# A change to a kernel

A Trainium2 kernel in raw Bass. Each change is traced through the code before it is run; then its result is given, and at the end why.

## The inputs

From the reference program:

~~~python
D_MODEL = 1024
BATCH = 1
SEQ = 512
DEPTH = 2
D_FF = 2816
EPS = 1e-6
ROPE_THETA = 10000.0
Q_BLOCK = 128
N_BRANCH = 3
SB_HEADS = 8
SB_HD = 64
MLA_HEADS = 8
MLA_NOPE = 64
MLA_ROPE = 32
MLA_V = 64
MLA_Q_LORA = 256
MLA_KV_LORA = 128
NSA_HEADS = 8
NSA_GROUPS = 2
NSA_REP = NSA_HEADS // NSA_GROUPS
NSA_HD = 64
CMP_LEN = 32
CMP_STRIDE = 16
CMP_HIDDEN = 128
SLC_LEN = 64
SLC_TOPK = 16
SLC_Q_CHUNK = 64
WIN = 512
FORCE_SCORE = 1e3
NEG_INF = -1e30
SB_W = SB_HEADS * SB_HD
NSA_KV_W = NSA_GROUPS * NSA_HD
IN_SIZES = (SB_W, SB_W, SB_W,
            MLA_Q_LORA, MLA_KV_LORA, MLA_ROPE,
            NSA_HEADS * NSA_HD,
            NSA_KV_W, NSA_KV_W, NSA_KV_W, NSA_KV_W, NSA_KV_W, NSA_KV_W,
            N_BRANCH * NSA_HEADS,
            N_BRANCH * D_MODEL)
N_IN = sum(IN_SIZES)
DEPTH_2 = 1
D_MIX = D_MODEL
GDN_HEADS = 4
GDN_DK = 128
GDN_DV = 128
MLSTM_HEADS = 4
MLSTM_DK = 128
MLSTM_DV = 128
N_DIR = 2
CONV_K = 5
CHUNK = 64
PEER_HEADS = 8
PEER_NKEYS = 128
def setup_inputs(seed=0):
    out = dict(first_inputs(seed))
    for name, value in second_inputs(seed + 1).items():
        if name != "x":
            out[name + "_2"] = value
    return out
def setup_inputs(seed=0):
    import zlib
    import numpy as np
    out = dict(_drawn_inputs(seed))
    spreads = {}
    factors = {'mla_q_norm': 4.257,
     'mla_kv_norm': 3.027,
     'mla_qk_gain_q': 4.301,
     'mla_qk_gain_k': 4.314,
     'nsa_q_gain': 4.6,
     'nsa_k_gain': 4.614,
     'gdn_norm_g_2': 17.104,
     'mlstm_i_bias_2': 31.639,
     'mlstm_norm_g_2': 21.248,
     'norm2_g_2': 9.908,
     'normf_g_2': 7.479}
    for name, (base, spread) in spreads.items():
        noise = np.random.default_rng([zlib.crc32(name.encode()), seed]).standard_normal(out[name].shape)
        drawn = base * np.exp(spread * noise) if base else spread * noise
        out[name] = __import__('jax').numpy.asarray(drawn.astype(out[name].dtype))
    for name, factor in factors.items():
        out[name] = (out[name] * factor).astype(out[name].dtype)
    return out
~~~

## The kernel

This version passes the check below. Parts that the changes do not touch are left out, as marked.

~~~python
from contextlib import ExitStack
import concourse.bass as bass
import numpy as np
from concourse import mybir
F32 = mybir.dt.float32
BF16 = mybir.dt.bfloat16
F32R = mybir.dt.float32r
U32 = mybir.dt.uint32
ALU = mybir.AluOpType
ACT = mybir.ActivationFunctionType
AX = mybir.AxisListType
P = 128
SEQ = 512
TB = SEQ // P
# ... lines 15 to 628 left out
                qk_out(n)
                if n - 1 + QK_SLOTS < QK_STEPS:
                    split_qk(n - 1 + QK_SLOTS)
                if n == 1:
                    split_tok(1)
            for step in range(TOK_STEPS):
                tok_copy(step)
                if step + SLOTS < TOK_STEPS:
                    split_tok(step + SLOTS)
                if step == 1:
                    latents()
                elif step == 2:
                    query_scales()
                    dve.wait_ge(tables_ready, 1)
                    queries(0)
                    queries(1)
                elif step == 3:
                    window_scales()
                    queries(2)
                elif step == 4:
                    queries(3)
        @block.gpsimd
        def _(pool):
            link = chained(pool, pool_chain)
            halves = lambda x: x.rearrange("p t (two c) -> p t two c", two=2)
            def times_gain(to, table, gain, turned):
                c = gain.shape[1]
                if not turned:
                    return nc.gpsimd.tensor_tensor(to, table, spread(gain, TB), ALU.mult)
                gain = gain.rearrange("p (one two c) -> p one two c", one=1, two=2)[:, :, ::-1, :].broadcast_to([P, TB, 2, c // 2])
                return nc.gpsimd.tensor_tensor(halves(to), halves(table), gain, ALU.mult)
            pool.wait_ge(gains_loaded, 48)
            for i in range(QK_SLOTS):
                pool.wait_ge(qk_done[i], QK_STEPS // QK_SLOTS)
            for i in range(2):
                for n, table in enumerate((m.nsa_cos, m.nsa_sin)):
                    times_gain(nsa_table[:, i, n], table, nsa_gain[:, i * HD:(i + 1) * HD], n == 1)
            of_rope = m.small[:, 32 + HD:32 + QK_MLA]
            for n, table in enumerate((m.mla_cos, m.mla_sin)):
                last = times_gain(m.mla_table[:, n], table, of_rope, n == 1)
            last.then_inc(tables_ready, 1)
            columns_in(pool, 0)
            columns_in(pool, 1)
            rope, half_turn, other = m.k_rope, turn_k[:, 0, :, 0:ROPE], turn_k[:, 1, :, 0:ROPE]
            link(nc.gpsimd.tensor_tensor(rope, kr, spread(m.small[:, 32 + QK_MLA + HD:32 + 2 * QK_MLA], TB), ALU.mult))
            link(nc.gpsimd.tensor_tensor(half_turn, rope, m.mla_cos, ALU.mult))
            link(nc.gpsimd.tensor_tensor(halves(other), halves(rope)[:, :, ::-1, :], halves(m.mla_sin), ALU.mult))
            link(nc.gpsimd.tensor_tensor(rope, half_turn, other, ALU.add))
            for i, name in enumerate(("sk", "wk")):
                pool.wait_ge(scales_ready, i + 1)
                x = tok(m, name).rearrange("p t (g c) -> p t g c", g=GROUPS)
                at_ = HEADS + i * GROUPS
                scale = sums[:, :, at_:at_ + GROUPS].rearrange("p t (g one) -> p t g one", one=1).broadcast_to([P, TB, GROUPS, HD])
                link(nc.gpsimd.tensor_tensor(x, x, scale, ALU.mult))
                for g in range(GROUPS):
                    k = x[:, :, g, :]
                    link(nc.gpsimd.tensor_tensor(turn_k[:, 0], k, nsa_table[:, 1, 0], ALU.mult))
                    link(nc.gpsimd.tensor_tensor(halves(turn_k[:, 1]), halves(k)[:, :, ::-1, :], halves(nsa_table[:, 1, 1]), ALU.mult))
                    link(nc.gpsimd.tensor_tensor(k, turn_k[:, 0], turn_k[:, 1], ALU.add))
def swapped(ap, heads, width):
    return ap.rearrange("p h (two c) -> p h two c", two=2)[:, :, ::-1, :]
def spread(ap, heads):
    return ap.rearrange("p (one c) -> p one c", one=1).broadcast_to([ap.shape[0], heads, ap.shape[1]])
def per_head(ap, width):
    return ap.rearrange("p (h one) -> p h one", one=1).broadcast_to([ap.shape[0], ap.shape[1], width])
def mla_prepare(core, m):
    nc = core.nc
    NQ, NKV = HEADS * QK_MLA, HEADS * 2 * HD
    w_uq = m.w_uq.rearrange("p (k c) -> p k c", k=2)
    latent_t = m.late[:, 0:1536].rearrange("p (k t) -> p k t", k=3)
    q_tok, k_tok = ([m.w[:, 8192 + (2 * i + j) * NQ:8192 + (2 * i + j + 1) * NQ] for i in range(2)] for j in range(2))
    by_head = lambda x: x.rearrange("p (h c) -> p h c", h=HEADS)
    key_scales = [m.small[:, 240 + 8 * i:248 + 8 * i] for i in range(2)]
    squares = [m.z[:, 2048 + i * 1280:2048 + (i + 1) * 1280] for i in range(2)]
    turn = m.z[:, 4608:4608 + 2 * HEADS * ROPE].rearrange("p (n h c) -> p n h c", n=2, h=HEADS)
    head_sums = m.small[:, 8:24]
    gains = m.small[:, 24:27]
    head_gain = m.small[0:QK_MLA, 27:29]
    turned, latent_copied, up_done, up_copied, squared, root_in, rooted = (
        core.sem(f"mla_{n}") for n in ("latent_turned", "latent_copied", "up_done", "up_copied", "squared", "root_in", "rooted"))
# ... lines 709 to 714 stand in the diff
        def _(sp):
            core.zero_past(sp)
        @block.tensor
        def _(pe):
            for c in range(3):
                for t in range(TB):
                    last = nc.tensor.transpose(m.bank[:, 4 + c, t * P:(t + 1) * P], m.latent[:, t, c * P:(c + 1) * P], m.ident[:])
                last.then_inc(turned, 1)
            def up(t):
                if t >= 1:
                    pe.wait_ge(up_copied, t)
                tokens = slice(t * P, (t + 1) * P)
                if t == 0:
                    pe.wait_ge(latent_copied, 2)
                for i in range(2):
                    for k in range(2):
                        nc.tensor.matmul(m.bank[:, i, 0:384], latent_t[:, k, tokens], w_uq[:, k, i * 384:(i + 1) * 384],
                                         start=k == 0, stop=k == 1)
                if t == 0:
                    pe.wait_ge(latent_copied, 3)
                for i in range(2):
                    last = nc.tensor.matmul(m.bank[:, 2 + i, :], latent_t[:, 2, tokens], m.w_ukv[:, i * 512:(i + 1) * 512],
                                            start=True, stop=True)
                last.then_inc(up_done, 1)
            up(0)
            for t in range(TB):
                if t + 1 < TB:
# ... lines 742 to 747 stand in the diff
                    for j in range(4):
                        h = (i % 2) * 4 + j
                        last = nc.tensor.transpose(m.bank[0:QK_MLA, 4 + i, j * P:(j + 1) * P],
                                                   src[:, h * QK_MLA:(h + 1) * QK_MLA], m.ident[:])
                    last.then_inc(heads_turned, 1)
        @block.scalar
        def _(act):
            for c in range(3):
                act.wait_ge(turned, c + 1)
                nc.scalar.activation(latent_t[:, c, :], m.bank[:, 4 + c, :], ACT.Copy, scale=gains[:, c:c + 1]).then_inc(latent_copied, 1)
            def copy_heads(t):
                for i, to in enumerate((m.mla_q, m.mla_q, m.mla_k, m.mla_k)):
                    act.wait_ge(heads_turned, 4 * t + i + 1)
                    h0 = (i % 2) * 4
                    nc.scalar.activation(to[:, h0:h0 + 4, t * P:(t + 1) * P], m.bank[0:QK_MLA, 4 + i, :].rearrange("p (h t) -> p h t", h=4),
                                         ACT.Copy, scale=head_gain[:, i // 2:i // 2 + 1]).then_inc(heads_copied, 1)
            for t in range(TB):
                act.wait_ge(up_done, t + 1)
                if t >= 2:
                    act.wait_ge(heads_turned, 4 * (t - 1))
                q, k = by_head(q_tok[t % 2]), by_head(k_tok[t % 2])
                nc.scalar.copy(q.rearrange("p (b h) c -> p b h c", b=2), m.bank[:, 0:2, 0:384].rearrange("p b (h c) -> p b h c", h=4))
                nc.scalar.copy(k[:, :, 0:HD], kv_of(0))
                nc.scalar.copy(m.mla_v[:, t, :].rearrange("p (h c) -> p h c", h=HEADS), kv_of(1)).then_inc(up_copied, 1)
                act.wait_ge(up_copied, t + 1)
                nc.scalar.activation(squares[t % 2][:, 0:NQ], q_tok[t % 2], ACT.Square)
                nc.scalar.activation(by_head(squares[t % 2][:, NQ:]), k[:, :, 0:HD], ACT.Square).then_inc(squared, 1)
                act.wait_ge(root_in, t + 1)
                nc.scalar.activation(head_sums, head_sums, ACT.Sqrt).then_inc(rooted, 1)
                if t >= 1:
                    copy_heads(t - 1)
            copy_heads(TB - 1)
        @block.vector
        def _(dve):
            link = chained(dve, dve_chain)
            for t in range(TB):
                q = by_head(q_tok[t % 2])
                dve.wait_ge(squared, t + 1)
                nc.vector.tensor_reduce(head_sums[:, 0:8], by_head(squares[t % 2][:, 0:NQ]), AX.X, ALU.add)
                link(nc.vector.tensor_reduce(head_sums[:, 8:16], by_head(squares[t % 2][:, NQ:]), AX.X, ALU.add))
                link(nc.vector.tensor_scalar(head_sums[:, 8:16], head_sums[:, 8:16], m.kr_sums[:, t:t + 1], None, ALU.add))
                nc.vector.tensor_scalar(head_sums, head_sums, 1.0 / QK_MLA, EPS, ALU.mult, ALU.add).then_inc(root_in, 1)
                dve.wait_ge(rooted, t + 1)
                link(nc.vector.reciprocal(head_sums, head_sums))
                if t >= 2:
                    dve.wait_ge(k_ready, t - 1)
                nc.vector.tensor_copy(key_scales[t % 2], head_sums[:, 8:16]).then_inc(key_scale, 1)
                link(nc.vector.tensor_scalar(head_sums[:, 0:8], head_sums[:, 0:8], QK_MLA ** -0.5, None, ALU.mult))
                link(nc.vector.tensor_tensor(q, q, per_head(head_sums[:, 0:8], QK_MLA), ALU.mult))
                x = q[:, :, HD:QK_MLA]
                link(nc.vector.tensor_tensor(turn[:, 0], x, spread(m.mla_table[:, 0, t, :], HEADS), ALU.mult))
                link(nc.vector.tensor_tensor(turn[:, 1].rearrange("p h (two c) -> p h two c", two=2), swapped(x, HEADS, ROPE),
                                             spread(m.mla_table[:, 1, t, :], HEADS).rearrange("p h (two c) -> p h two c", two=2), ALU.mult))
                nc.vector.tensor_tensor(x, turn[:, 0], turn[:, 1], ALU.add).then_inc(q_ready, 1)
                dve.wait_ge(q_ready, t + 1)
        @block.gpsimd
        def _(pool):
            for t in range(TB):
                k = by_head(k_tok[t % 2])
                pool.wait_ge(key_scale, t + 1)
                nc.gpsimd.tensor_tensor(k[:, :, 0:HD], k[:, :, 0:HD], per_head(key_scales[t % 2], HD), ALU.mult)
                nc.gpsimd.tensor_tensor(k[:, :, HD:QK_MLA], spread(m.k_rope[:, t, :], HEADS), per_head(key_scales[t % 2], ROPE), ALU.mult)\
                    .then_inc(k_ready, 1)
def attention(core, m, name, q_of, branches, mask, out, stick=False, extra=None, fetched=None, input_gain=None):
    nc = core.nc
    PAIRED = HEADS // 2
    units = [(b, j, n) for b in range(TB) for j in range(PAIRED) for n in range(len(branches))]
    UNITS = len(units)
    RING, WIDE = 3, 2
    TURN = 3 if stick else 2
    PRODUCT = TURN + 1
    SBANK, TBANK, OBANK = 0, 4, 6
    probs, turned_p = m.probs, m.turned_p
    score_done, max_done, exp_done, ready = (core.sem(f"{name}_{n}") for n in ("score_done", "max_done", "exp_done", "ready"))
    p_turned, p_copied_act, p_copied_dve = (core.sem(f"{name}_{n}") for n in ("p_turned", "p_copied_act", "p_copied_dve"))
    pv_done, o_copied, chain, x_hi_ready, first_loaded = (
        core.sem(f"{name}_{n}") for n in ("pv_done", "o_copied", "chain", "x_hi_ready", "first_loaded"))
    x_hi, x_lo = merge_input(m)
    def keys_at(n):
        return (units[n][0] + 1) * P
# ... lines 828 to 831 left out
    with nc.Block() as block:
# ... lines 833 to 840 left out
        def _(pe):
# ... lines 842 to 852 left out
            def turn(n):
# ... lines 854 to 858 left out
                for e in range(2):
                    for kb in range(b + 1):
                        last = nc.tensor.transpose(m.bank[:, TBANK + e, kb * P:(kb + 1) * P], probs[:, n % RING, e, kb * P:(kb + 1) * P],
                                                   m.ident[:])
# ... lines 863 to 961 left out
            if stick:
                link(nc.vector.memset(m.ones_row[:], 1.0))
                link(nc.vector.memset(m.left.rearrange("p n e k -> p (n e k)"), 1.0))
            for n in range(UNITS + TURN):
                if not stick and n < UNITS:
                    top(n)
                if 0 <= n - 1 < UNITS:
                    (left_over if stick else scale)(n - 1)
                if 0 <= n - TURN < UNITS:
                    copy_turned(n - TURN)
                if input_gain is not None and n < UNITS and n % TB == 2:
                    k = n // TB
                    dve.wait_ge(x_hi_ready, k + 1)
                    nc.vector.scalar_tensor_tensor(x_lo[:, k, :], m.x[:, k, :], input_gain[:, k:k + 1], x_hi[:, k, :], ALU.mult, ALU.subtract)
        if stick:
            @block.gpsimd
            def _(pool):
                for n in range(UNITS):
                    keys = keys_at(n)
                    slot = n % RING
                    for e in range(2):
                        pool.wait_ge(max_done, 2 * n + e + 1)
                        if n >= RING:
                            pool.wait_ge(p_turned, 2 * (n - RING) + e + 1)
                        nc.gpsimd.tensor_tensor(probs[:, slot, e, 0:keys], m.odds[:, slot, e, 0:keys], m.left[:, slot, e, 1:keys + 1],
                                                ALU.mult).then_inc(ready, 1)
def constants():
    def angles(width, positions):
        half = width // 2
        inv = np.exp(np.float32(-np.log(10000.0)) * np.arange(half, dtype=np.float32) * np.float32(2.0 / width))
        ang = positions.astype(np.float32)[:, None] * inv.astype(np.float32)[None, :]
        c, s = np.cos(ang), np.sin(ang)
        return np.concatenate([c, c], 1), np.concatenate([-s, s], 1)
    def by_block(table):
        return table.reshape(TB, P, -1).transpose(1, 0, 2).reshape(P, -1)
    def rows(table):
        out = np.zeros((P, table.shape[1]), np.float32)
        out[:len(table)] = table
        return out
    pos = np.arange(SEQ)
    ends = np.arange(N_CMP) * CMP_STRIDE + CMP_LEN - 1
    i = np.arange(P)
    (mla_cos, mla_sin), (nsa_cos, nsa_sin), (end_cos, end_sin) = angles(ROPE, pos), angles(HD, pos), angles(HD, ends)
    seen = ends[None, :] <= pos[:, None]
    return {
        "ident": np.eye(P),
        "causal": np.where(i[None, :] <= i[:, None], 0.0, NEG),
        "strict": np.where(i[None, :] < i[:, None], 0.0, NEG),
        "mla_cos": by_block(mla_cos), "mla_sin": by_block(mla_sin),
        "nsa_cos": by_block(nsa_cos), "nsa_sin": by_block(nsa_sin),
        "end_cos": rows(end_cos), "end_sin": rows(end_sin),
        "cmp_fill": by_block(np.where(seen, 0.0, NEG)), "cmp_seen": by_block(seen.astype(np.float32)),
    }
def const_array():
    return np.concatenate([np.asarray(v, np.float32) for v in constants().values()], axis=1)
def const_places():
    places, n = {}, 0
    for name, table in constants().items():
        places[name] = (n, n + table.shape[1])
        n += table.shape[1]
    return places, n
def nsa_prepare(core, m):
    nc = core.nc
    PAIR = CMP_LEN // 2
    HID = PAIR * CMP_HIDDEN
    HH = HEADS // 2
    WIDE = TB * HH * N_CMP
    w1 = m.w[:, 8192:8192 + 2 * HID].rearrange("p (kv l h) -> p kv l h", kv=2, l=PAIR)
    scores = m.z[:, 0:2 * WIDE].rearrange("p (e x) -> p e x", e=2)
    groups = m.z[:, 0:2 * WIDE].rearrange("p (g n) -> p g n", n=N_CMP)
    windows = m.z[:, 2816:2816 + 2 * GROUPS * N_CMP * PAIR].rearrange("p (kv l g n) -> p kv l g n", kv=2, g=GROUPS, l=PAIR)
    hidden = m.z[:, 4800:4800 + 4 * N_CMP].rearrange("p (g n) -> p g n", g=4)
    kc_tok = m.z[0:N_CMP, 4928:4928 + 128].rearrange("p (h c) -> p h c", h=GROUPS)
    kc_turn = m.z[0:N_CMP, 5056:5056 + 256].rearrange("p (n h c) -> p n h c", n=2, h=GROUPS)
    kc_twice = m.z[0:N_CMP, 5312:5312 + 256]
    turned_p = m.cmp_turned
    top = m.small[:, 0:2 * TB * HH]
    total = m.small[:, 32:32 + 2 * TB * HH]
    kc_sums = m.small[0:N_CMP, 100:100 + GROUPS]
    gains = m.nsa_small[:, 0:2 * HD]
# ... lines 1042 to 1047 stand in the diff
    q_turned, q_copied, k_turned, k_copied, vc_copied, kc_copied = (
        core.sem(f"nsa_{n}") for n in ("q_turned", "q_copied", "k_turned", "k_copied", "vc_copied", "kc_copied"))
    kc_ready, kc_turned, kc_squared, kc_rooted, gates_ready = (
        core.sem(f"nsa_{n}") for n in ("kc_ready", "kc_turned", "kc_squared", "kc_rooted", "gates_ready"))
    score_done, less_max, exp_done, weighed, scaled, turned, p_copied_act, p_copied_dve, chain = (
        core.sem(f"cmp_{n}") for n in ("score_done", "less_max", "exp_done", "weighed", "scaled", "turned", "p_copied_act",
                                       "p_copied_dve", "chain"))
    def copy_place(i):
        return turned_p[:, i * HH:(i + 1) * HH, :], m.bank[0:N_CMP, P_BANKS[i % len(P_BANKS)], :].rearrange("p (h t) -> p h t", h=HH)
    with nc.Block() as block:
        @block.sync
        def _(sp):
            core.zero_past(sp)
        @block.tensor
        def _(pe):
            def turn_queries(t):
                for c in range(4):
                    last = nc.tensor.transpose(m.bank[:, Q_BANK[t], c * P:(c + 1) * P], tok(m, "nq")[:, t, c * P:(c + 1) * P], m.ident[:])
                last.then_inc(q_turned, 1)
            def turn_keys(t):
                for i, name in enumerate(("sk", "wk")):
                    src = tok(m, name)[:, t, :]
                    straight, crossed = (m.bank[:, K_BANK[t], (2 * i + j) * P:(2 * i + j + 1) * P] for j in range(2))
                    nc.tensor.transpose(straight, src, m.ident[:])
                    for g in range(GROUPS):
                        last = nc.tensor.matmul(crossed[pair_half(1 - g), :], src[:, g * HD:(g + 1) * HD], m.ident[:], start=True, stop=True)
                last.then_inc(k_turned, 1)
            for i, name in enumerate(("ck", "cv")):
                for g in range(GROUPS):
                    for t in range(TB):
                        for odd in range(2):
                            last = nc.tensor.matmul(m.bank[pair_half(odd), 4 + 2 * i + g, t * HD:(t + 1) * HD],
                                                    tok(m, name)[:, t, g * HD:(g + 1) * HD], m.ident[:, odd::2], start=True, stop=True)
            last.then_inc(cmp_turned, 1)
            for t in range(3):
                turn_queries(t)
            for kv in range(2):
                pe.wait_ge(windows_ready, 4 * kv + 4)
                to = m.bank[:, HIDDEN, kv * GROUPS * N_CMP:(kv + 1) * GROUPS * N_CMP]
                for l in range(PAIR):
                    last = nc.tensor.matmul(to, w1[:, kv, l, :], windows[:, kv, l].rearrange("p g n -> p (g n)"), start=l == 0,
                                            stop=l == PAIR - 1)
            last.then_inc(hidden_done, 1)
            turn_queries(3)
            for t in range(3):
                turn_keys(t)
            pe.wait_ge(hidden_ready, 1)
            for kv, (to, done) in enumerate((((KC, 128), kc_done), ((VC, 0), vc_done))):
                if kv == 1:
                    pe.wait_ge(q_copied, 3)
                for g in range(GROUPS):
                    last = nc.tensor.matmul(m.bank[0:N_CMP, to[0], to[1] + g * HD:to[1] + (g + 1) * HD], hidden[:, 2 * kv + g, :],
                                            w2[:, kv, :], start=True, stop=True)
                last.then_inc(done, 1)
            turn_keys(3)
            pe.wait_ge(kc_ready, 1)
            for g in range(GROUPS):
                last = nc.tensor.transpose(m.bank[:, KC, 256 + g * N_CMP:256 + (g + 1) * N_CMP], kc_twice[:, g * P:(g + 1) * P],
                                           m.ident[0:N_CMP, 0:N_CMP])
            last.then_inc(kc_turned, 1)
            pe.wait_ge(q_copied, TB)
            pe.wait_ge(k_copied, 1)
            pe.wait_ge(kc_copied, 1)
            for b in range(TB):
                for h in range(HEADS):
                    at_ = (b * HH + h // 2) * N_CMP
# ... lines 1114 to 1119 stand in the diff
            for b in range(TB):
                for e in range(2):
                    i = 2 * b + e
                    if i >= len(P_BANKS):
                        before = i - len(P_BANKS)
                        pe.wait_ge(p_copied_dve if before % 2 else p_copied_act, before // 2 + 1)
                    for j in range(HH):
                        at_ = (b * HH + j) * N_CMP
                        last = nc.tensor.transpose(m.bank[0:N_CMP, P_BANKS[i % len(P_BANKS)], j * P:(j + 1) * P],
                                                   scores[:, e, at_:at_ + N_CMP], m.ident[:])
                    last.then_inc(turned, 1)
        @block.scalar
        def _(act):
            def copy_queries(t):
                act.wait_ge(q_turned, t + 1)
                nc.scalar.copy(m.nsa_q[:, :, t * P:(t + 1) * P], m.bank[:, Q_BANK[t], :].rearrange("p (c t) -> p c t", c=4))\
                    .then_inc(q_copied, 1)
            nc.scalar.activation(tok(m, "gate"), tok(m, "gate"), ACT.Sigmoid).then_inc(gates_ready, 1)
            for t in range(3):
                copy_queries(t)
            act.wait_ge(hidden_done, 1)
            nc.scalar.activation(hidden, m.bank[:, HIDDEN, 0:4 * N_CMP].rearrange("p (g n) -> p g n", g=4), ACT.Gelu_apprx_tanh)\
                .then_inc(hidden_ready, 1)
            copy_queries(3)
            act.wait_ge(vc_done, 1)
            nc.scalar.copy(m.v_cmp, m.bank[0:N_CMP, VC, 0:2 * HD].rearrange("p (g c) -> p g c", g=GROUPS)).then_inc(vc_copied, 1)
            act.wait_ge(kc_squared, 1)
            nc.scalar.activation(kc_sums, kc_sums, ACT.Sqrt).then_inc(kc_rooted, 1)
            act.wait_ge(kc_turned, 1)
            nc.scalar.copy(m.k_cmp, m.bank[:, KC, 256:256 + GROUPS * N_CMP].rearrange("p (g n) -> p g n", g=GROUPS)).then_inc(kc_copied, 1)
            act.wait_ge(less_max, 1)
            nc.scalar.activation(m.z[:, 0:2 * WIDE], m.z[:, 0:2 * WIDE], ACT.Exp).then_inc(exp_done, 1)
            for i in range(0, 2 * TB, 2):
                act.wait_ge(turned, i + 1)
                nc.scalar.copy(*copy_place(i)).then_inc(p_copied_act, 1)
        @block.vector
        def _(dve):
            link = chained(dve, chain)
            def copy_keys(t):
                dve.wait_ge(k_turned, t + 1)
                nc.vector.tensor_copy(m.nsa_k[:, :, t * P:(t + 1) * P], m.bank[:, K_BANK[t], :].rearrange("p (c t) -> p c t", c=4))\
                    .then_inc(k_copied, 1)
            def windows_of(table):
                return table.rearrange("p t (one n) -> p t one n", one=1).broadcast_to([P, TB, HH, N_CMP])
            def by_head(x):
                return x.rearrange("p (t h n) -> p t h n", t=TB, h=HH)
            dve.wait_ge(cmp_turned, 1)
            half = CMP_STRIDE // 2
            for kv in range(2):
                for odd in range(2):
                    rows = slice(odd * HD, (odd + 1) * HD)
                    turned_kv = m.bank[rows, 4 + 2 * kv:6 + 2 * kv, 0:SEQ // 2]
                    for part in range(2):
                        src = turned_kv[:, :, part * half:part * half + N_CMP * half].rearrange("p g (n l) -> p l g n", l=half)
                        pos = place[rows, kv, odd::2][:, part * half:(part + 1) * half]
                        pos = pos.rearrange("p (l g n) -> p l g n", g=1, n=1).broadcast_to([HD, half, GROUPS, N_CMP])
                        nc.vector.tensor_tensor(windows[rows, kv, part * half:(part + 1) * half], src, pos, ALU.add)\
                            .then_inc(windows_ready, 1)
            for t in range(3):
                copy_keys(t)
            dve.wait_ge(kc_done, 1)
            link(nc.vector.tensor_copy(kc_tok, m.bank[0:N_CMP, KC, 128:128 + 2 * HD].rearrange("p (g c) -> p g c", g=GROUPS)))
            link(nc.vector.tensor_tensor(kc_turn[:, 0], kc_tok, kc_tok, ALU.mult))
            link(nc.vector.tensor_reduce(kc_sums, kc_turn[:, 0], AX.X, ALU.add))
            nc.vector.tensor_scalar(kc_sums, kc_sums, 1.0 / HD, EPS, ALU.mult, ALU.add).then_inc(kc_squared, 1)
            dve.wait_ge(kc_rooted, 1)
            link(nc.vector.reciprocal(kc_sums, kc_sums))
            link(nc.vector.tensor_tensor(kc_tok, kc_tok, per_head(kc_sums, HD), ALU.mult))
            link(nc.vector.tensor_tensor(kc_tok, kc_tok, spread(gains[0:N_CMP, HD:2 * HD], GROUPS), ALU.mult))
            link(nc.vector.tensor_tensor(kc_turn[:, 0], kc_tok, spread(m.end_cos[0:N_CMP, :], GROUPS), ALU.mult))
            link(nc.vector.tensor_tensor(kc_turn[:, 1].rearrange("p h (two c) -> p h two c", two=2), swapped(kc_tok, GROUPS, HD),
                                         spread(m.end_sin[0:N_CMP, :], GROUPS).rearrange("p h (two c) -> p h two c", two=2), ALU.mult))
            twice = kc_twice.rearrange("p (h two c) -> p h two c", two=2, c=HD)
            for i in range(2):
                last = nc.vector.tensor_tensor(twice[:, :, i, :], kc_turn[:, 0], kc_turn[:, 1], ALU.add)
            last.then_inc(kc_ready, 1)
            copy_keys(3)
            dve.wait_ge(score_done, 1)
            for e in range(2):
                link(nc.vector.tensor_tensor(by_head(scores[:, e]), by_head(m.bank[:, SCORE + e, 0:WIDE]), windows_of(m.cmp_fill),
# ... lines 1200 to 1498 left out
def allocate(core, m):
# ... lines 1500 to 1526 left out
    m.ident, m.causal, m.strict = c["ident"], c["causal"], c["strict"]
# ... lines 1528 to 1535 left out
    m.bank = core.ctx.enter_context(nc.psum_tensor("bank", [P, 8, SEQ], F32))
def load_start(core, m, a, leaving):
# ... lines 1538 to 1541 left out
    with nc.Block() as block:
# ... lines 1543 to 1558 left out
        def _(dve):
# ... lines 1560 to 1566 left out
            nc.vector.tensor_copy(m.ident_bf[:], m.ident)
            nc.vector.tensor_scalar(m.ident_neg[:], m.ident, -1.0, None, ALU.mult)
# ... lines 1569 to 1750 left out
def gate_rows(core, m):
# ... lines 1752 to 1761 left out
    with nc.Block() as block:
# ... lines 1763 to 1766 left out
        def _(pe):
            for bank, kind in enumerate(("a", "i", "f")):
                for t in range(TB):
                    last = nc.tensor.transpose(m.bank[0:GATE_ROWS, bank, t * P:(t + 1) * P],
                                               m.gates[:, t, KINDS[kind] * GATE_ROWS:(KINDS[kind] + 1) * GATE_ROWS], m.ident)
                last.then_inc(turned, 1)
            pe.wait_ge(ready, 3)
            for kind, src in enumerate((G, shift, xf)):
                for t in range(TB):
                    last = nc.tensor.transpose(m.bank[:, 3 + kind, t * GATE_ROWS:(t + 1) * GATE_ROWS],
                                               src[:, t * P:(t + 1) * P], m.ident[0:GATE_ROWS, 0:GATE_ROWS])
# ... lines 1778 to 1789 left out
        def _(dve):
# ... lines 1791 to 1823 left out
            for d in range(DIRS):
                rows = m.ident[0:GATE_ROWS, d * BACK:d * BACK + GH]
# ... lines 1826 to 1948 left out
def gated_norm(core, m, name, at_chunk, func, gain, coming=None):
# ... lines 1950 to 1959 left out
    with nc.Block() as block:
# ... lines 1961 to 2007 left out
        def _(pe):
            pe.wait_ge(scaled, TB)
            for h in range(GH):
                for t in range(TB):
                    last = nc.tensor.transpose(m.bank[:, h, t * P:(t + 1) * P], m.o_tok[:, t, h * P:(h + 1) * P], m.ident)
# ... lines 2013 to 2027 left out
def conv_and_turn(core, m):
# ... lines 2029 to 2048 left out
    with nc.Block() as block:
# ... lines 2050 to 2119 left out
        def _(pe):
            def turn(to, at_chunk, t, done):
                for h in range(GH):
                    last = nc.tensor.transpose(m.bank[:, to + t, h * P:(h + 1) * P], m.cv[:, at_chunk + h, t * P:(t + 1) * P], m.ident)
                last.then_inc(done, 1)
            def spread_rate(n):
                for t in range(TB):
                    last = nc.tensor.matmul(m.bank[:, HIGH + n % GH, t * P:(t + 1) * P],
                                            rate[:, n * TB + t:n * TB + t + 1].broadcast_to([P, P]), m.ident, start=True, stop=True)
# ... lines 2129 to 2151 left out
            for h in range(GH):
                pe.wait_ge(v_read, h + 1)
                for t in range(TB):
                    last = nc.tensor.transpose(m.bank[:, LOW + h, t * P:(t + 1) * P], m.o_tok[:, t, h * P:(h + 1) * P], m.ident)
# ... lines 2156 to 2165 left out
def delta_inverse(core, m):
# ... lines 2167 to 2189 left out
    with nc.Block() as block:
# ... lines 2191 to 2213 left out
        def _(pe):
# ... lines 2215 to 2227 left out
            def turn(n, d, b, src, needs):
# ... lines 2229 to 2233 left out
                for h in range(GH):
                    last = nc.tensor.transpose(m.bank[:, bank(n, d), h * P:(h + 1) * P], heads(src)[:, h, :], m.ident)
# ... lines 2236 to 2291 left out
        def _(dve):
# ... lines 2293 to 2295 left out
            ident = spread(m.ident, GH)
            for b in range(ROUNDS):
# ... lines 2298 to 2311 left out
                for d in range(LANES):
                    wait_made(dve, "turned_D", d, b)
                    w = buf[d]
                    link[d](nc.vector.tensor_tensor(heads(result(b, d)), heads(m.bank[:, bank("turned_D", d), :]), ident, ALU.add))
# ... lines 2316 to 2564 left out
        def step(instruction, carried=False):
# ... lines 2566 to 2759 left out
def experts(core, m, a, out):
# ... lines 2761 to 2796 left out
    with nc.Block() as block:
# ... lines 2798 to 2815 left out
        def _(pe):
            def turn_h(t):
                for k in range(DK):
                    last = nc.tensor.transpose(wide(H_BANK[t % 2])[:, k * P:(k + 1) * P], m.h[:, k, t * P:(t + 1) * P], m.ident)
                last.then_inc(turned, 1)
            def begin_sum(t):
                if t >= 2:
                    pe.wait_ge(result_ready, t - 1)
                for k in range(DK):
                    nc.tensor.matmul(wide(PE_BANK[t % 2])[:, k * P:(k + 1) * P], m.x[:, k, t * P:(t + 1) * P], m.ident,
# ... lines 2826 to 2851 left out
        def _(act):
            def diagonals(step, i):
                for n in multiplied(step):
                    act.wait_ge(used_v[n], use(step, i))
                    nc.scalar.activation(diagonal[:, n, :], m.ident, ACT.Copy, scale=place(step, i, n)).then_inc(diagonal_ready[n], 1)
# ... lines 2857 to 3130 left out
        core, m = Core(nc, ctx), Memory()
# ... lines 3132 to 3146 left out
~~~

## The check

Each version is built for the chip and then run in the instruction-level simulator with its race detector on. The run must end, and the outputs must be finite and agree with the reference within bounds. A version can fail by a data race, a semaphore race, a deadlock, NaN or inf, wrong values, a read of memory that it has not written, or a refusal by the build. The simulator fills memory that was never written with NaN and refuses most reads of bytes that still belong to an earlier tile. The race detector takes semaphore waits and drains, with what follows from them, as order. Queue order serves between TensorE's matmuls and transposes, except in the row-tile case below; on another engine it does not order a compute instruction's write after an earlier compute instruction's read, whatever the distance. It also counts as data races, when nothing orders them, two engines on one PSUM bank and 32-partition quadrant, reads included; two matmuls from different row tiles of one tiling mode into one bank and quadrant; and two Pool instructions in which different Q7 cores both read or both write the same 16 partitions, the cores being counted from each operand's start partition. A wait on an engine's compute instruction covers its earlier compute instructions. Most reads of SBUF or PSUM bytes last written under another tensor's name are refused, padding included.

## Change 1, to the kernel above

~~~diff
--- before.py
+++ after.py
@@ -709,6 +709,7 @@
     key_scale, q_ready, k_ready, heads_turned, heads_copied = (
         core.sem(f"mla_{n}") for n in ("key_scale", "q_ready", "k_ready", "heads_turned", "heads_copied"))
     dve_chain, pool_chain = core.sem("mla_dve_chain"), core.sem("mla_pool_chain")
+    WARM = (14, 14, 20)
     kv_of = lambda i: m.bank[:, 2:4, :].rearrange("p b (h two c) -> p (b h) two c", two=2, c=HD)[:, :, i, :]
     with nc.Block() as block:
         @block.sync
@@ -742,6 +743,10 @@
                     up(t + 1)
                 q, k = (q_tok[t % 2], q_ready), (k_tok[t % 2], k_ready)
                 for i, (src, ready) in enumerate((q, q, k, k)):
+                    if i == 2 and t >= 1:
+                        pe.wait_ge(heads_copied, 4 * (t - 1) + 3)
+                        for _ in range(WARM[t - 1]):
+                            nc.tensor.transpose(m.bank[:, 6, 0:P], m.ident[:], m.ident[:])
                     pe.wait_ge(ready, t + 1)
                     if t >= 1:
                         pe.wait_ge(heads_copied, 4 * (t - 1) + i + 1)
@@ -1042,6 +1047,7 @@
     place = m.nsa_small[:, 2 * HD:2 * HD + 2 * CMP_LEN].rearrange("p (kv l) -> p kv l", kv=2)
     w2 = m.nsa_small[:, 192:192 + 2 * HD].rearrange("p (kv c) -> p kv c", kv=2)
     HIDDEN, KC, VC, SCORE = 3, 3, 2, 4
+    WARM = 48
     Q_BANK, K_BANK, P_BANKS = (0, 1, 2, 4), (5, 6, 7, 0), (6, 7, 0, 1, 2)
     cmp_turned, windows_ready, hidden_done, hidden_ready, kc_done, vc_done = (
         core.sem(f"nsa_cmp_{n}") for n in ("turned", "windows_ready", "hidden_done", "hidden_ready", "kc_done", "vc_done"))
@@ -1114,6 +1120,8 @@
                     last = nc.tensor.matmul(m.bank[:, SCORE + h % 2, at_:at_ + N_CMP], m.nsa_q[pair_half(h), h // 2, b * P:(b + 1) * P],
                                             m.k_cmp[pair_half(h), h // HH, :], start=True, stop=True)
             last.then_inc(score_done, 1)
+            for _ in range(WARM):
+                nc.tensor.transpose(m.bank[:, KC, 0:P], m.ident[:], m.ident[:])
             pe.wait_ge(scaled, 1)
             pe.wait_ge(k_copied, TB)
             pe.wait_ge(vc_copied, 1)
~~~

### Trace

1. The hunks in order:
- `mla_prepare` gains the Python tuple `WARM = (14, 14, 20)`.
- Its tensor program, at `i == 2 and t >= 1`, gains a wait on `heads_copied` and 14, 14 or 20 transposes of `m.ident` into bank 6, columns 0:128.
- `nsa_prepare` gains `WARM = 48`.
- Its tensor program, after `score_done`, gains 48 transposes of `m.ident` into bank `KC` = 3, columns 0:128.
- No semaphore, buffer or increment is added.

2. Names and indices. `WARM[t - 1]` is reached for t = 1, 2, 3, so the indices are 0, 1, 2 in a tuple of three. The loop variable `_` is local to the tensor function and is not used as a value. Each `WARM` belongs to its own function. This closes.

3. Operand legality. `m.ident` is a [128, 128] constant, already the third operand of every transpose here. As `in_` it gives a [128, 128] output. Bank 6 columns 0:128 take 512 bytes of a 2 KiB bank, in an F32 PSUM tensor. The source is SBUF and fp32, like the output. `ident` comes from the constants and is read in the same block by the latent transposes, so it is written. This closes.

4. Can the added wait in `mla_prepare` hang? It is `pe.wait_ge(heads_copied, 4 * (t - 1) + 3)`: 3 for t=1, 7 for t=2, 11 for t=3. The scalar engine adds 1 per copy in `copy_heads(t-1)`, called in its iteration t.
For t=1 it needs `up_done` 2, given by `up(1)`, issued while the tensor engine was at t=0. It also needs `root_in` 2, from the vector engine after `squared` 2, and `heads_turned` 1 to 4, from the finished t=0 pass. Nothing there depends on the i=2 or i=3 turns of t=1.
The vector engine's `k_ready` wait at t>=2 asks for t-1 and is met by Pool, which needs only `key_scale`. For t=3, value 11 comes from `copy_heads(2)`, which needs `heads_turned` up to 11, issued in pass 2. The `up(t + 1)` call precedes the turns as before. The old code waits for the same 3, 7, 11 at i=2, only after `ready`. Moving it forward makes no cycle, because none of those increments waits on this `ready`.

5. Does a warm write meet a reader of bank 6? Its readers are the latent copy with c=2 (4 + c = 6) and the copy with i=2 in `copy_heads`. The first is covered by `latent_copied` 3 in `up(0)`. The second, for t-1, is copy number 4(t-1)+3, exactly the count waited for. The next read of bank 6 waits for `heads_turned` 4t+3, set after the real transposes.
The scalar engine may still be on i=3 of t-1, but that is bank 7. Token copies read banks 0 to 3. The vector and Pool programs touch no PSUM in this block.

6. Do warm values survive into the data? At t=1 the warm writes cover columns 0:128, partitions 0:128. Then `j` = 0..3 rewrites columns 0:512 on partitions 0:96, and the copy reads only `0:QK_MLA`. The Trainium skill's PSUM page says matmuls complete in program order, so the real values land last. Both kinds contract over all 128 rows, so no different row tiles meet. This closes.

7. Bank 3 in `nsa_prepare`. Earlier uses: hidden sums at 0:124, read by the Gelu, with `hidden_ready` waited for; the key product at 128:256, read by the vector copy into `kc_tok`, ahead of `kc_ready`, which is waited for; the turned keys at 256:318, read into `m.k_cmp`, with `kc_copied` 1 waited for. All three waits stand on the tensor engine before the score loop, so before the warm writes.

8. Could another engine use bank 3 later or meanwhile? The printed scalar work is exp on `m.z` and `copy_place` on banks 6, 0, 2 and 7. The vector engine runs `copy_keys(3)` on bank 0 and reads score banks 4 and 5. `P_BANKS` excludes 3. The vector tail is left out from line 1200; the printed lines give it no use of bank 3.

9. Row tiles. Score matmuls use 64-row tiles through `pair_half(h)`, but write banks 4 and 5. Might the 31-row transpose of `kc_twice` into bank 3 overlap the 128-row warm ones? `kc_copied` follows `kc_turned`, so it has finished. The following probability turns write other banks.

10. Accumulation and counting. Could a cleared zero region break an open group? None is open: the bank 3 groups ended with `stop`, and the scores are in other banks. `last` is not reassigned by the warm loops, and each later increment follows a fresh `last`. The added work only delays the turns.

11. Forecast: a pass. The riskiest new access is the write to bank 3, beside earlier scalar and vector reads; `pe.wait_ge(kc_copied, 1)` together with `kc_ready` closes it. In the other block, the wait for `4 * (t - 1) + 3` closes bank 6. The hidden vector tail is the remaining uncertainty.

Verdict before the run: it passes the check (chance of passing: 95 in 100).

### Result

The version passed the check. It also gave the right result on a Trainium2 chip.

## Why change 1 passed

A near version failed with a data race:

~~~text
PsumBankConflict: PSUM bank conflict (core 0): Activation READ(bank) and the earlier PE WRITE(bank) both use PSUM bank 0, partitions 0-31, and nothing orders them: the earlier instruction is PE instruction #2430 and engine Activation is only synchronized with PE instructions through #2410.
Prior Instruction I-2575 :  PE Matmult out=[dt.float32@bank_set+384:[[4096, 128], [1, 128]]] in=[dt.float32@const_sb_set:[[1528, 128], [1, 128]], dt.float32@const_sb_set:[[1528, 128], [1, 128]]] start_tensor_calc=True stop_tensor_calc=True is_transpose=True tile_size=(128, 128) tile_position=(0, 0) 
[cut]
~~~

From that version to this one:

~~~diff
--- before.py
+++ after.py
@@ -745,8 +745,7 @@
                 for i, (src, ready) in enumerate((q, q, k, k)):
                     if i == 2 and t >= 1:
-                        if t + 1 == TB:
-                            pe.wait_ge(up_copied, TB)
+                        pe.wait_ge(heads_copied, 4 * (t - 1) + 3)
                         for _ in range(WARM[t - 1]):
-                            nc.tensor.transpose(m.bank[:, 0, 384:512], m.ident[:], m.ident[:])
+                            nc.tensor.transpose(m.bank[:, 6, 0:P], m.ident[:], m.ident[:])
                     pe.wait_ge(ready, t + 1)
                     if t >= 1:
~~~

The easiest place to break is the filler write into `m.bank[:, 6, 0:P]`. Bank 6 is read by the scalar engine in `copy_heads` at `i == 2`. The line `pe.wait_ge(heads_copied, 4 * (t - 1) + 3)` asks for 3, 7, 11, which is the copy of bank 6 for block t-1. The next read of bank 6 waits for `heads_turned` 4t+3, after the real transposes.

The near version wrote `m.bank[:, 0, 384:512]`. No copy reads those columns, but they share bank 0 with `m.bank[:, 0:2, 0:384]`. For t = 1 and 2 the filler followed `up(t + 1)`, whose `up_done` lets the scalar engine start reading bank 0, and nothing ordered the two; only the last trip waited for `up_copied` right before its filler. The message shows this: Activation is synchronized with PE only through #2410, likely the `up` matmul that increments `up_done`, and #2430 is a filler past it. Which t is not named.

The rule, from the check and the Trainium skill's PSUM page, is that order is needed per bank and 32-partition quadrant, disjoint columns included. In `nsa_prepare`, bank 3 is released by `hidden_ready`, `kc_ready` and `kc_copied` before its fillers.

The trace in hindsight. The forecast was right. Step 5 decided it: the wait counts 3, 7, 11 match the bank 6 copies, and of the copies of t-1 only that of bank 7 may still be running; the token copies read banks 0 to 3. Steps 7 and 8 do the same for bank 3. Step 3 is false in "already the third operand of every transpose here" if taken as the full [128, 128]: the `kc_twice` transpose takes `m.ident[0:N_CMP, 0:N_CMP]`, 31 by 31. Legality is untouched. The other counts hold, among them 4 * 31 = 124 and 256 + 62 = 318. Step 8 rested on the left-out vector tail; the simulator pass settles that doubt for the checker, and the chip run gave the right result.

To carry over. When filler transposes are added to keep the tensor engine busy, list every other engine's reads and writes of the whole target bank, not of the columns written, and check on each loop trip that the wait covers the last of them and that the next one is signalled only after the fillers.
